# A change to a kernel

A Trainium2 kernel in Tile for eight cores. Each change is traced through the code before it is run; then its result is given, and at the end why.

## The inputs

From the reference program:

~~~python
D_MODEL = 1024
BATCH = 1
SEQ = 256
DEPTH = 1
GMLP_WIDTH = D_MODEL
GMLP_GROUPS = 4
GMLP_CHUNK = 128
N_HEADS = 8
HEAD_DIM = D_MODEL // N_HEADS
ATTN_WIDTH = N_HEADS * HEAD_DIM
MOBA_BLOCK = 256
MOBA_TOPK = 3
MOBA_QCHUNK = 16
N_EXPERTS = 32
TOP_K = 4
D_EXPERT = D_MODEL
SWIGLU_LIMIT = 7.0
SWIGLU_ALPHA = 1.702
MOE_BLOCK = 256
LN_EPS = 1e-5
DEEPNORM_ALPHA = (2 * DEPTH) ** 0.25
DEEPNORM_BETA = (8 * DEPTH) ** -0.25
IN_SPLITS = (GMLP_WIDTH, GMLP_WIDTH, ATTN_WIDTH, ATTN_WIDTH, ATTN_WIDTH, D_MODEL, D_MODEL)
IN_COLS = sum(IN_SPLITS)
kernel_name = "hybrid_gmlp_moba_moe_deepnorm"
_drawn_inputs = setup_float32
def setup_float32(seed: int = 0) -> dict:
    key = jax.random.key(0)
    ks = jax.random.split(key, 24)
    f32 = jnp.float32
    def nrm(k, shape, scale):
        return jax.random.normal(k, shape, f32) * scale
    D, L, E, F = D_MODEL, DEPTH, N_EXPERTS, D_EXPERT
    C, G = GMLP_CHUNK, GMLP_GROUPS
    return {
        "x": nrm(ks[0], (BATCH, SEQ, D), 1.0),
        "ln_in_g": 1.0 + nrm(ks[1], (D,), 0.02),
        "ln_in_b": nrm(ks[2], (D,), 0.02),
        "w_in": nrm(ks[3], (L, D, IN_COLS), D ** -0.5),
        "gmlp_ln_g": 1.0 + nrm(ks[4], (L, GMLP_WIDTH), 0.02),
        "gmlp_ln_b": nrm(ks[5], (L, GMLP_WIDTH), 0.02),
        "w_spatial": nrm(ks[6], (L, G, C, C), C ** -0.5),
        "b_spatial": 1.0 + nrm(ks[7], (L, G, C), 0.02),
        "w_branch_a": nrm(ks[8], (L, GMLP_WIDTH, D), GMLP_WIDTH ** -0.5),
        "w_branch_b": nrm(ks[9], (L, ATTN_WIDTH, D), ATTN_WIDTH ** -0.5),
        "w_out": nrm(ks[10], (L, D, D), DEEPNORM_BETA * D ** -0.5),
        "ln_mix_g": 1.0 + nrm(ks[11], (L, D), 0.02),
        "ln_mix_b": nrm(ks[12], (L, D), 0.02),
        "w_router": nrm(ks[13], (L, D, E), D ** -0.5),
        "b_router": nrm(ks[14], (L, E), 0.01),
        "w_up": nrm(ks[15], (L, E, D, 2 * F), D ** -0.5),
        "b_up": nrm(ks[16], (L, E, 2 * F), 0.01),
        "w_down": nrm(ks[17], (L, E, F, D), DEEPNORM_BETA * F ** -0.5),
        "b_down": nrm(ks[18], (L, E, D), 0.01),
        "ln_ffn_g": 1.0 + nrm(ks[19], (L, D), 0.02),
        "ln_ffn_b": nrm(ks[20], (L, D), 0.02),
    }
def setup_float32(seed=0):
    import zlib
    import numpy as np
    out = dict(_drawn_inputs(seed))
    spreads = {}
    factors = {'gmlp_ln_g': 74.075,
     'gmlp_ln_b': 79.767,
     'b_spatial': 58.538,
     'b_router': 3.477,
     'b_up': 8.0,
     'b_down': 8.0,
     'ln_ffn_g': 23.04,
     'ln_ffn_b': 23.807}
    for name, (base, spread) in spreads.items():
        noise = np.random.default_rng([zlib.crc32(name.encode()), seed]).standard_normal(out[name].shape)
        drawn = base * np.exp(spread * noise) if base else spread * noise
        out[name] = __import__('jax').numpy.asarray(drawn.astype(out[name].dtype))
    for name, factor in factors.items():
        out[name] = (out[name] * factor).astype(out[name].dtype)
    return out
def setup_inputs():
    return {k: jnp.asarray(v).astype(jnp.bfloat16) for k, v in setup_float32(0).items()}
~~~

## The kernel

This version passes the check below. Parts that the changes do not touch are left out, as marked.

~~~python
from concourse import mybir
import concourse.bass as bass
C8 = ("core_a", "core_b", "hbm")
C4 = ("core_a", "core_b")
GROUPS = [list(range(8))]
BF = mybir.dt.bfloat16
FH = mybir.dt.float16
F32 = mybir.dt.float32
I32 = mybir.dt.int32
ALU = mybir.AluOpType
ACTF = mybir.ActivationFunctionType
ET = mybir.EngineType
AX = mybir.AxisListType
EPS = 1e-5
ALPHA = 2.0 ** 0.25
YS = 1.0 / 64.0
DEPTH = 4
NWARM = 13
def input_shard_spec():
    return {
        "gmlp_ln_g": (None, C8),
        "gmlp_ln_b": (None, C8),
        "w_spatial": (None, C4, None, None),
        "b_spatial": (None, C4, None),
        "w_branch_a": (None, None, C8),
        "w_branch_b": (None, None, C8),
        "w_out": (None, C8, None),
        "w_up": (None, C8, None, None),
        "b_up": (None, C8, None),
        "w_down": (None, C8, None, None),
        "b_down": (None, C8, None),
    }
def kernel(tc, ins, outs):
    nc = tc.nc
    v, s, g, pe, sy = nc.vector, nc.scalar, nc.gpsimd, nc.tensor, nc.sync
    with (
        tc.sbuf_pool(name="wts", bufs=1) as wp,
        tc.sbuf_pool(name="keep", bufs=1) as kp,
        tc.sbuf_pool(name="work", bufs=2) as rp,
        tc.psum_pool(name="ps", bufs=1) as pp,
    ):
        _body(tc, nc, v, s, g, pe, sy, wp, kp, rp, pp, ins, outs)
def _body(tc, nc, v, s, g, pe, sy, wp, kp, rp, pp, ins, outs):
    KB = 1024
    def PA():
        return pp.tile([128, 512], F32, name="pa", tag="A", bufs=4)
    def PB(dt=F32):
        return pp.tile([128, 2048 // mybir.dt.size(dt)], dt, name="pb", tag="B", bufs=4)
    def K(shape, dt, name):
        return kp.tile(shape, dt, name=name)
    def nbytes(shape, dt):
        n = mybir.dt.size(dt)
        for d in shape[1:]:
            n *= d
        return (n + 31) // 32 * 32
    off = [144 * KB]
    off2 = [144 * KB]
    def EA(shape, dt, name):
        off[0] -= nbytes(shape, dt)
        assert off[0] >= 96 * KB, off[0]
        return wp.tile(shape, dt, name=name, offset=off[0])
    def EB(shape, dt, name):
        off2[0] -= nbytes(shape, dt)
        assert off2[0] >= 124 * KB, off2[0]
        return wp.tile(shape, dt, name=name, offset=off2[0])
    pid = nc.partition_id(engines=[ET.SP, ET.Pool])
    xt = [EA([128, 1024], BF, f"x{t}") for t in range(2)]
    xh = [EA([128, 1024], FH, f"xh{t}") for t in range(2)]
    x = ins["x"][0]
    for t in range(2):
        sy.dma_start(out=xt[t][:], in_=x[t * 128:(t + 1) * 128, :])
    rows = EA([81, 128], BF, "rows")
    NT = 7
    win = [EA([128, 8, 128], BF, f"win{i}") for i in range(NT)]
    wb = EA([128, 8, 128], BF, "wb")
    xo = EA([128, 256], BF, "xo")
    def xo_load(t):
        sy.dma_start(
            out=xo[t * 64:(t + 1) * 64, :],
            in_=x[bass.ds(pid * 16 + t * 128, 16), :].rearrange("p (q c) -> q p c", q=4),
        )
    xo_load(0)
    sy.dma_start(out=wb[:], in_=ins["w_branch_b"][0].rearrange("(p k) c -> p k c", k=8))
    s.dma_start(out=rows[0:8, :], in_=ins["ln_in_g"][:].rearrange("(k c) -> k c", c=128))
    s.dma_start(out=rows[8:16, :], in_=ins["ln_in_b"][:].rearrange("(k c) -> k c", c=128))
    s.dma_start(out=rows[16:80, :], in_=ins["b_up"][0].rearrange("e (j c) -> (e j) c", c=128))
    s.dma_start(out=rows[80:81, :], in_=ins["gmlp_ln_g"][:, :])
    wsp = EA([128, 128], BF, "wsp")
    crow = EA([1, 256], BF, "crow")
    grow = EA([4, 6, 256], BF, "grow")
    wr = EA([128, 8, 32], BF, "wr")
    br = EA([1, 32], BF, "br")
    bd = K([4, 1024], BF, "bd")
    wa = EA([128, 8, 128], BF, "wa")
    wo = EA([128, 1024], BF, "wo")
    s.dma_start(out=wr[:], in_=ins["w_router"][0].rearrange("(k p) e -> p k e", p=128))
    def grow_load(en, i):
        k = ("ln_in_g", "ln_in_b", "ln_mix_g", "ln_mix_b", "ln_ffn_g", "ln_ffn_b")[i]
        a = ins[k][:] if len(ins[k].shape) == 1 else ins[k][0]
        en.dma_start(out=grow[:, i, :], in_=a.rearrange("(q c) -> q c", q=4))
    wv = ins["w_in"][0].rearrange("(k p) (s c) -> p k s c", p=128, s=NT)
    for n, i in enumerate((1, 0, 2, 3, 4, 5, 6)):
        sy.dma_start(out=win[i][:], in_=wv[:, :, i, bass.ds(pid * 128, 128)])
        if n == 1:
            sy.dma_start(out=wsp[:], in_=ins["w_spatial"][0, 0])
        if n == 2:
            xo_load(1)
        if n in (4, 5):
            grow_load(sy, n)
    sy.dma_start(out=wa[:], in_=ins["w_branch_a"][0].rearrange("(p k) c -> p k c", k=8))
    sy.dma_start(out=wo[:], in_=ins["w_out"][0])
    ident = K([128, 128], FH, "ident")
    v.memset(ident[:], 0.0)
    g.affine_select(out=ident[:], in_=ident[:], compare_op=ALU.not_equal, fill=1.0, base=0, pattern=[[-1, 128]], channel_multiplier=1)
    identb = K([128, 128], BF, "identb")
    v.tensor_copy(out=identb[:], in_=ident[:])
    mhalf = K([128, 2], F32, "mhalf")
    v.memset(mhalf[:], -0.5)
    junk = K([128, 1], F32, "junk")
    v.memset(junk[:], 0.0)
    s.activation(out=junk[:], in_=junk[:], func=ACTF.Gelu)
    mneg = K([128, 128], BF, "mneg")
    v.memset(mneg[:], 0.0)
    g.affine_select(out=mneg[:], in_=mneg[:], compare_op=ALU.is_ge, fill=1e30, base=0, pattern=[[-1, 128]], channel_multiplier=1)
    g.dma_start(out=crow[0:1, 0:128], in_=ins["gmlp_ln_b"][:, :])
    g.dma_start(out=crow[0:1, 128:256], in_=ins["b_spatial"][0])
    for i in range(4):
        grow_load(g, i)
    g.dma_start(out=br[:], in_=ins["b_router"][:, :])
    g.dma_start(out=bd[:], in_=ins["b_down"][0])
    wz = wp.tile([128, 512], BF, name="wz", offset=0)
    v.memset(wz[:], 0.0)
    pw = PA()
    for _ in range(NWARM):
        pe.matmul(pw[:], lhsT=wz[:, 0:128], rhs=wz[:], start=True, stop=True)
    stream = []
    Wg, Wu, Wd = {}, {}, {}
    def pace():
        n = len(stream)
        if n > DEPTH:
            tc.add_manual_dep(
                stream[-1].ins,
                stream[n - 1 - DEPTH].ins.name,
                mybir.DependencyInfo(mybir.DependencyClass.Sync, mybir.DependencyReason.DATA),
                reason="pace",
            )
    def load_expert(e):
        base = (e % 3) * 48 * KB
        up = ins["w_up"][0, e].rearrange("(k p) (h c n) -> p k h c n", p=128, h=2, c=4)
        fine = e < 2
        for c in range(4):
            for h, W in ((0, Wg), (1, Wu)):
                t = wp.tile([128, 8, 256], BF, name=f"w{h}{e}_{c}", offset=base + (2 * c + h) * 4 * KB)
                W[e, c] = t
                for k in ((0, 4), (4, 8)) if fine else ((0, 8),):
                    stream.append(sy.dma_start(out=t[:, k[0]:k[1], :], in_=up[:, k[0]:k[1], h, c, :]))
                    pace()
        for i in range(4):
            t = wp.tile([128, 2, 1024], BF, name=f"wd{e}_{i}", offset=base + (32 + i * 4) * KB)
            for j in range(2):
                Wd[e, 2 * i + j] = t[:, j, :]
            for j in ((0, 1), (1, 2)) if fine or (e, i) == (3, 3) else ((0, 2),):
                stream.append(
                    sy.dma_start(
                        out=t[:, j[0]:j[1], :],
                        in_=ins["w_down"][0, e, i * 256 + j[0] * 128:i * 256 + j[1] * 128, :].rearrange("(j p) n -> p j n", p=128),
                    )
                )
                pace()
    st_m = K([128, 2, 2], F32, "st_m")
    st_r = K([128, 8, 4], F32, "st_r")
    ya_m = K([128, 256], FH, "ya_m")
    yb_m = K([128, 256], FH, "yb_m")
    ya_r = EA([128, 8, 256], FH, "ya_r")
    yb_r = EA([128, 8, 256], FH, "yb_r")
    p_m = EB([128, 2, 1024], FH, "p_m")
    p_r = K([128, 2, 1024], FH, "p_r")
# ... lines 178 to 180 left out
    G_r = K([128, 2, 4], F32, "G_r")
    f_r = p_r
    o_m = K([128, 256], BF, "o_m")
    o_r = h_r
    shared = [st_r, ya_r, yb_r, p_r, h_r, G_r]
    with tc.collective(replica_groups=GROUPS, shared_outs=[t[:] for t in shared], sems=14) as cc:
        sems = list(cc.sems)
        def xchg(dst, src, i, src_ap=None, **kw):
            inc = cc.remote_dma_broadcast_einops(
                dst[:], src[:] if src_ap is None else src_ap, remote_sem=sems[i], **kw)
            cc.wait_inc(sems[i], inc, acquire=[dst[:]])
        cols = K([128, 81], F32, "cols")
        ptr = PB(BF)
        pe.transpose(ptr[:, 0:81], rows[:], identb[0:81, 0:81])
        v.tensor_copy(out=cols[:], in_=ptr[:, 0:81])
        for _ in range(4):
            pe.matmul(pw[:], lhsT=wz[:, 0:128], rhs=wz[:], start=True, stop=True)
        hT = EA([128, 8, 2, 128], FH, "hT")
        for t in range(2):
            bs = rp.tile([128, 2, 6], F32, name="bs")
            for i in range(2):
                v.bn_stats(out=bs[:, i, :], in_=xt[t][:, i * 512:(i + 1) * 512])
            mv = rp.tile([128, 2], F32, name="mv")
            v.bn_aggr(out=mv[:], in_=bs[:])
            rs = rp.tile([128, 1], F32, name="rs")
            v.tensor_scalar(out=rs[:], in0=mv[:, 1:2], scalar1=EPS, scalar2=None, op0=ALU.add)
            g.tensor_tensor(out=rs[:], in0=rs[:], in1=mhalf[:, 0:1], op=ALU.pow)
            v.tensor_scalar(out=xh[t][:], in0=xt[t][:], scalar1=mv[:, 0:1], scalar2=rs[:], op0=ALU.subtract, op1=ALU.mult)
        pk = [PB(FH) for _ in range(2)]
        for t in range(2):
            for k in range(8):
                o = pk[k // 4][:].rearrange("p (k t n) -> p k t n", k=4, t=2)[:, k % 4, t, :]
                pe.transpose(o, xh[t][:, k * 128:(k + 1) * 128], ident[:])
        for k in range(8):
            o = hT[:, k].rearrange("p t n -> p (t n)")
            i = pk[k // 4][:].rearrange("p (k n) -> p k n", k=4)[:, k % 4, :]
            if k < 4:
                v.tensor_scalar(out=o, in0=i, scalar1=cols[:, k:k + 1], scalar2=cols[:, 8 + k:9 + k], op0=ALU.mult, op1=ALU.add)
            else:
                s.activation(out=o, in_=i, func=ACTF.Identity, bias=cols[:, 8 + k:9 + k], scale=cols[:, k:k + 1])
        def projT(i):
            p = PA()
            for k in range(8):
                pe.matmul(p[:, 0:256], lhsT=win[i][:, k, :], rhs=hT[:, k].rearrange("p t n -> p (t n)"), start=(k == 0), stop=(k == 7))
            return p
        def projN(i):
            p = PA()
            for t in range(2):
                for k in range(8):
                    pe.matmul(p[:, t * 128:(t + 1) * 128], lhsT=hT[:, k, t, :], rhs=win[i][:, k, :], start=(k == 0), stop=(k == 7))
            return p
        va = EA([128, 2, 128], F32, "va")
        p = projN(1)
        s.activation(out=va[:].rearrange("p t c -> p (t c)"), in_=p[:, 0:256], func=ACTF.Gelu)
        for t in range(2):
            bs = rp.tile([128, 6], F32, name="bs1")
# ... lines 237 to 248 left out
        p = projT(3)
        s.copy(out=kT[:], in_=p[:, 0:256])
        vt = EA([128, 2, 128], FH, "vt")
        p = projN(4)
        v.tensor_copy(out=vt[:].rearrange("p t c -> p (t c)"), in_=p[:, 0:256])
        sc = []
        for t in range(2):
            p = PB()
            pe.matmul(p[:, 0:128 * (t + 1)], lhsT=qT[:, t * 128:(t + 1) * 128], rhs=kT[:, 0:128 * (t + 1)], start=True, stop=False)
            pe.matmul(p[:, t * 128:t * 128 + 128], lhsT=identb[:], rhs=mneg[:], start=False, stop=True)
            sc.append(p)
        ex = EB([128, 2, 256], FH, "ex")
        D = EB([128, 2, 128], FH, "D")
        for t in range(2):
            n = 128 * (t + 1)
            mn = rp.tile([128, 1], F32, name="mn")
            v.tensor_reduce(out=mn[:], in_=sc[t][:, 0:n], axis=AX.X, op=ALU.min)
            sm = rp.tile([128, 1], F32, name="sm")
# ... lines 267 to 270 left out
        PT1 = EB([128, 128], FH, "PT1")
        p = PB()
        pe.matmul(p[:, 0:128], lhsT=ex[:, 0, 0:128], rhs=D[:, 0, :], start=True, stop=True)
        pe.matmul(p[:, 128:256], lhsT=ex[:, 1, 0:128], rhs=D[:, 1, :], start=True, stop=True)
        pe.matmul(p[:, 256:384], lhsT=ex[:, 1, 128:256], rhs=D[:, 1, :], start=True, stop=True)
        v.tensor_copy(out=PT0[:], in_=p[:, 0:256])
        v.tensor_copy(out=PT1[:], in_=p[:, 256:384])
        p = PB()
        pe.matmul(p[:, 0:256], lhsT=vt[:, 0, :], rhs=PT0[:], start=True, stop=False)
        pe.matmul(p[:, 128:256], lhsT=vt[:, 1, :], rhs=PT1[:], start=False, stop=True)
        v.tensor_copy(out=yb_m[:], in_=p[:, 0:256])
        xchg(yb_r, yb_m, 2, repeat="R (c k) f -> S (R c) k f", sizes={"k": 8})
        gts = []
        for i, scl in ((5, 0.5), (6, 0.5 * YS)):
# ... lines 285 to 287 left out
            v.tensor_scalar(out=th[:], in0=th[:], scalar1=1.0, scalar2=scl, op0=ALU.add, op1=ALU.mult)
            gts.append(th)
        g.affine_select(out=wsp[:], in_=wsp[:], compare_op=ALU.is_ge, fill=0.0, base=0, pattern=[[-1, 128]], channel_multiplier=1)
        p = PB(BF)
        pe.transpose(p[:, 0:128], wsp[:], identb[:])
        wT = EB([128, 128], BF, "wT")
        v.tensor_copy(out=wT[:], in_=p[:, 0:128])
        onec = K([128, 1], BF, "onec")
        v.memset(onec[:], 1.0)
        p = PB()
        pe.matmul(p[0:1, 0:128], lhsT=onec[:], rhs=wT[:], start=True, stop=True)
        rsum = K([1, 128], F32, "rsum")
        s.copy(out=rsum[:], in_=p[0:1, 0:128])
        crf = K([1, 256], F32, "crf")
        v.tensor_copy(out=crf[:], in_=crow[:])
        onef = K([1, 128], F32, "onef")
        v.memset(onef[:], 1.0)
        p = PB()
        pe.matmul(p[:, 0:128], lhsT=crf[0:1, 0:128], rhs=rsum[:], start=True, stop=False)
        pe.matmul(p[:, 0:128], lhsT=onef[:], rhs=crf[0:1, 128:256], start=False, stop=True)
        Rb = EB([128, 2, 128], F32, "Rb")
        for t in range(2):
            s.copy(out=Rb[:, t, :], in_=p[:, 0:128])
        mall = K([128, 2, 2], F32, "mall")
        v.tensor_reduce(out=mall[:].rearrange("p t m -> p (t m)"), in_=st_r[:].rearrange("p r f -> p f r"), axis=AX.X, op=ALU.add)
# ... lines 313 to 359 left out
        def ln_own(src, sq, gi, out, square=True):
            if square:
                xs = rp.tile([128, 256], FH, name="xs", bufs=1)
# ... lines 363 to 366 left out
            m2 = rp.tile([128, 1], F32, name="m2")
            v.tensor_scalar(out=m2[:], in0=p[:, 0:1], scalar1=p[:, 0:1], scalar2=-1.0, op0=ALU.mult, op1=ALU.mult)
            rs = rp.tile([128, 1], F32, name="rso")
            v.tensor_scalar(out=rs[:], in0=m2[:], scalar1=p[:, 1:2], scalar2=EPS, op0=ALU.add, op1=ALU.max)
            g.tensor_tensor(out=rs[:], in0=rs[:], in1=mhalf[:, 0:1], op=ALU.pow)
            xn = rp.tile([128, 256], F32, name="xn", bufs=1)
# ... lines 373 to 404 left out
        xchg(p_r, p_m, 3, rearrange="R (S p) t n -> S (R p) t n")
        def fold(src, parts=((0, 0), (0, 1), (1, 0), (1, 1)), p=None, first=True):
            p = PB() if p is None else p
            for t, a in parts:
                j = t * 2 + a
                for h_, bm in ((0, b0), (1, b1)):
                    q = 2 * a + h_
                    pe.matmul(
                        p[32 * j:32 * j + 32, 0:256], lhsT=bm[:], rhs=src[:, t, q * 256:(q + 1) * 256],
                        start=(first and h_ == 0), stop=(h_ == 1), skip_group_check=not first)
            return p
# ... lines 416 to 421 left out
        s.copy(out=h_m[:], in_=h2[:])
        inc = cc.remote_dma_broadcast_einops(
            h_r[:], h_m[:], remote_sem=sems[4], repeat="R (t q p) c -> S (R p) t (q c)", sizes={"t": 2, "q": 4})
        cc.wait_inc(sems[4], inc, acquire=[h_r[:]])
        p = PB()
        for i in range(2):
            pe.transpose(p[:, i * 128:(i + 1) * 128], h2[:, i * 128:(i + 1) * 128], identf[:])
        h2T = EB([128, 2, 4, 32], F32, "h2T")
        for i in range(2):
            (v.tensor_copy if i == 0 else s.copy)(
                out=h2T[:, i].rearrange("c q (t p) -> c t q p", t=2),
                in_=p[:, i * 128:(i + 1) * 128].rearrange("c (t q p) -> c t q p", t=2, q=4),
            )
        p = PB()
        for i in range(2):
            for q in range(4):
                pe.matmul(p[0:32, 0:32], lhsT=h2T[:, i, q, :], rhs=wrf[:, q * 2 + i, :], start=(q == 0 and i == 0), stop=False)
        pe.matmul(p[0:32, 0:32], lhsT=onef[0:1, 0:32], rhs=brf[:], start=False, stop=True)
        pw2 = PA()
        for _ in range(7):
            pe.matmul(pw2[:], lhsT=identb[:], rhs=h_r[:, 0, 0:512], start=True, stop=True)
        lg = K([32, 32], F32, "lg")
        v.tensor_copy(out=lg[:], in_=p[0:32, 0:32])
# ... lines 445 to 453 left out
        v.tensor_scalar(out=G_m[:], in0=eg[:], scalar1=gsum[:], scalar2=None, op0=ALU.mult)
        inc = cc.remote_dma_broadcast_einops(
            G_r[:], G_m[:], remote_sem=sems[5], rearrange="R (t p) (S e) -> S (R p) t e", sizes={"t": 2, "S": 8})
        cc.wait_inc(sems[5], inc, acquire=[G_r[:]])
        s.activation(out=junk[0:32, :], in_=eg[:, 0:1], func=ACTF.Silu)
        v.tensor_scalar(out=h2[:], in0=h2[:], scalar1=ALPHA, scalar2=None, op0=ALU.mult)
# ... lines 460 to 462 left out
        v.memset(uinc[:], 1.0)
        g.affine_select(out=uinc[:], in_=uinc[:], compare_op=ALU.is_ge, fill=0.0, base=0, pattern=[[1, 128]], channel_multiplier=-1)
        ones = K([128, 128], FH, "ones")
        v.memset(ones[:], 1.0)
        iota1 = K([128, 384], FH, "iota1")
        for o_ in (0, 64):
            g.iota(iota1[:, o_:384 if o_ else 64], pattern=[[1, 320 if o_ else 64]], base=1, channel_multiplier=0, allow_small_or_imprecise_dtypes=True)
        colu = K([128, 4, 8], F32, "colu")
        v.tensor_scalar(
# ... lines 472 to 475 left out
        ST = K([128, 2, 3, 256], FH, "ST")
        Dg = K([128, 2, 2, 128], FH, "Dg")
        A = K([128, 8, 320], FH, "actT")
        v.memset(A[:, :, 256:320], 0.0)
        ye0 = K([128, 512], BF, "ye0")
        ye = K([128, 2, 1024], BF, "ye")
        GG = [K([128, 2, 256], FH, f"gg{i}") for i in range(2)]
        RL = [K([128, 2, 256], FH, f"rl{i}") for i in range(2)]
        SG = [K([128, 2, 256], FH, f"sg{i}") for i in range(2)]
# ... lines 485 to 487 left out
        v.tensor_scalar(out=m[:], in0=G_r[:], scalar1=0.0, scalar2=None, op0=ALU.is_gt)
        ppos = PB()
        pe.matmul(ppos[:, 0:8], lhsT=uinc[:], rhs=m[:].rearrange("p t e -> p (t e)"), start=True, stop=False)
        pe.matmul(ppos[:, 4:8], lhsT=ones[:], rhs=m[:, 0, :], start=False, stop=True)
        pcnt = PB()
        for t in range(2):
            pe.matmul(pcnt[0:1, 0:4], lhsT=ones[:, 0:1], rhs=m[:, t, :], start=(t == 0), stop=(t == 1))
# ... lines 495 to 504 left out
        S = K([128, 4, 2, 384], BF, "S")
        def build_S(e):
            for t in range(2):
                v.tensor_scalar(out=S[:, e, t, :], in0=iota1[:], scalar1=pos[:, t, e:e + 1], scalar2=None, op0=ALU.is_equal)
        with tc.manual_schedule(engines={ET.PE, ET.Activation, ET.DVE, ET.Pool}):
            R1 = {}
            ENG = (("pe", pe, ET.PE), ("s", s, ET.Activation), ("v", v, ET.DVE))
            _, vals = nc.values_load_multi_w_load_instructions(
                ci[0:1, :], engines=[x_[2] for x_ in ENG], min_val=1, max_val=512,
                skip_runtime_bounds_check_because="the counts are clamped to 32..256 tokens and the widths are 1 or 512 by construction")
            def regs(e):
                for nm_, en, _et in ENG:
                    n = vals[e]
                    R1[nm_, "n", e] = en.shape_register(e)
                    en.move_shape([R1[nm_, "n", e]], [[(1, n)]])
                    if nm_ != "pe":
                        R1[nm_, "x", e] = en.shape_register(8 + e)
                        en.move_shape([R1[nm_, "x", e]], [[(1, n), (256, 2)]])
            def regs2(e):
                for b in (1, 2):
                    for nm_, en, _et in ENG:
                        R1[nm_, b, e] = en.shape_register(16 + 2 * e + b - 1)
                        en.move_shape([R1[nm_, b, e]], [[(1, vals[4 * b + e])]])
            def dyn(ap, who, kind, e):
                return ap.shape_from_register(R1[who, kind, e])
            def gather(e):
                for kk in range(4):
                    p = PB()
                    for k2 in range(2):
                        k = kk * 2 + k2
                        for t in range(2):
                            pe.matmul(
                                dyn(p[:, k2 * 256:(k2 + 1) * 256], "pe", "n", e), lhsT=h_r[:, t, k * 128:(k + 1) * 128],
                                rhs=dyn(S[:, e, t, 64:320], "pe", "n", e), start=(t == 0), stop=(t == 1))
                    o = XeT[e % 2][:, 2 * kk:2 * kk + 2, :]
                    i = p[:].rearrange("p (k n) -> p k n", k=2)
                    if kk % 2 == 0:
                        v.tensor_copy(out=dyn(o, "v", "x", e), in_=dyn(i, "v", "x", e))
                    else:
                        s.activation(out=dyn(o, "s", "x", e), in_=dyn(i, "s", "x", e), func=ACTF.Copy)
            def diag(e):
                for t in range(2):
                    v.tensor_scalar(out=Dg[:, e % 2, t, :], in0=ident[:], scalar1=Gs[:, t, e:e + 1], scalar2=None, op0=ALU.mult)
            def slots(e):
                p, q = PB(), PB()
                for t in range(2):
                    cs = slice(t * 128, (t + 1) * 128)
                    for o, lt in (
                        (p[:, cs], S[:, e, t, 0:128]),
                        (q[:, cs], S[:, e, t, 128:256]),
                        (q[:, 256 + t * 128:256 + (t + 1) * 128], S[:, e, t, 256:384]),
                    ):
                        pe.matmul(o, lhsT=lt, rhs=Dg[:, e % 2, t, :], start=True, stop=True)
                v.tensor_copy(out=ST[:, e % 2, 0, :], in_=p[:, 0:256])
                s.copy(out=ST[:, e % 2, 1:3, :].rearrange("p b n -> p (b n)"), in_=q[:])
            def fill(p, n):
                for _ in range(n):
                    pe.matmul(p[:], lhsT=identb[:], rhs=h_r[:, 0, 0:512], start=True, stop=True, skip_group_check=True)
            def up(e):
                pend = None
                def finish(c):
                    i = c % 2
                    v.tensor_scalar(out=dyn(RL[i][:], "v", "x", e), in0=dyn(RL[i][:], "v", "x", e), scalar1=14.0, scalar2=-6.0, op0=ALU.min, op1=ALU.add)
                    v.tensor_tensor(out=A[:, 2 * c:2 * c + 2, 0:256], in0=SG[i][:], in1=RL[i][:], op=ALU.mult)
                for c in range(4):
                    i = c % 2
                    pgu = []
                    for W in (Wg, Wu):
                        p = PB()
                        if e == 3:
                            fill(p, 1)
                        for jj in range(2):
                            for k in range(8):
                                pe.matmul(
                                    dyn(p[:, jj * 256:(jj + 1) * 256], "pe", "n", e),
                                    lhsT=W[e, c][:, k, jj * 128:(jj + 1) * 128],
                                    rhs=dyn(XeT[e % 2][:, k, :], "pe", "n", e), start=(k == 0), stop=(k == 7))
                        pgu.append(p)
                    for jj in range(2):
                        j = 2 * c + jj
                        v.tensor_scalar(
                            out=dyn(GG[i][:, jj, :], "v", "n", e), in0=dyn(pgu[0][:, jj * 256:(jj + 1) * 256], "v", "n", e),
                            scalar1=cols[:, 16 + e * 16 + j:17 + e * 16 + j], scalar2=7.0, op0=ALU.add, op1=ALU.min)
                    for jj in range(2):
                        j = 2 * c + jj
                        s.activation(
                            out=dyn(RL[i][:, jj, :], "s", "n", e), in_=dyn(pgu[1][:, jj * 256:(jj + 1) * 256], "s", "n", e),
                            func=ACTF.Relu, bias=colu[:, e, j:j + 1])
                    s.activation(out=dyn(SG[i][:], "s", "x", e), in_=dyn(GG[i][:], "s", "x", e), func=ACTF.Silu, scale=1.702)
                    if c == 0 and e < 3:
                        regs(e + 1)
                        regs2(e + 1)
                    if c == 2:
                        if e < 3:
                            gather(e + 1)
                        else:
                            combine(e - 1)
                            slots(e)
                    if pend is not None:
                        finish(pend)
                    pend = c
                finish(pend)
            def down(e):
                def first(p0, j):
                    for hh in range(2):
                        pe.matmul(p0[64 * hh:64 * hh + 64, :], lhsT=A[:, j, 0:64], rhs=Wd[e, j][:, hh * 512:(hh + 1) * 512], start=(j == 0), stop=(j == 7))
                def more(p, b, j, hh):
                    pe.matmul(
                        dyn(p[:], "pe", b, e), lhsT=A[:, j, 128 * b - 64:128 * b + 64],
                        rhs=dyn(Wd[e, j][:, hh * 512:(hh + 1) * 512], "pe", b, e), start=(j == 0), stop=(j == 7))
                def out_more(p, b, hh):
                    o, i = ye[:, b - 1, hh * 512:(hh + 1) * 512], p[:]
                    if hh == 0:
                        v.tensor_copy(out=dyn(o, "v", b, e), in_=dyn(i, "v", b, e))
                    else:
                        s.activation(out=dyn(o, "s", b, e), in_=dyn(i, "s", b, e), func=ACTF.Copy)
                if e < 3:
                    for b, hh in ((1, 0), (1, 1), (2, 0), (2, 1)):
                        p = PB()
                        for j in range(8):
                            more(p, b, j, hh)
                        out_more(p, b, hh)
                    p0 = PB()
                    for j in range(8):
                        first(p0, j)
                    v.tensor_copy(out=ye0[:], in_=p0[:])
                else:
                    p0 = [PB() for _ in range(2)]
                    q = [PB() for _ in range(2)]
                    for i in range(4):
                        for j in (2 * i, 2 * i + 1):
                            for hh in range(2):
                                more(q[hh], 1, j, hh)
                        for j in (2 * i, 2 * i + 1):
                            for n in range(2):
                                for hh in range(2):
                                    c0 = hh * 512 + n * 256
                                    pe.matmul(
                                        p0[n][64 * hh:64 * hh + 64, 0:256], lhsT=A[:, j, 0:64],
                                        rhs=Wd[e, j][:, c0:c0 + 256], start=(j == 0), stop=(j == 7))
                    for hh in range(2):
                        out_more(q[hh], 1, hh)
                    s.copy(out=ye0[:, 0:256], in_=p0[0][:, 0:256])
                    v.tensor_copy(out=ye0[:, 256:512], in_=p0[1][:, 0:256])
                    for hh in range(2):
                        p = PB()
                        for j in range(8):
                            more(p, 2, j, hh)
                        out_more(p, 2, hh)
            def combine(e):
                def main(t):
                    for hh in range(2):
                        pe.matmul(
                            Y[t][hh][:], lhsT=ST[64 * hh:64 * hh + 64, e % 2, 0, t * 128:(t + 1) * 128],
                            rhs=ye0[64 * hh:64 * hh + 64, :], start=False, stop=False, skip_group_check=True)
                def rest(t):
                    for b in (1, 2):
                        for hh in range(2):
                            pe.matmul(
                                dyn(Y[t][hh][:], "pe", b, e), lhsT=ST[:, e % 2, b, t * 128:(t + 1) * 128],
                                rhs=dyn(ye[:, b - 1, hh * 512:(hh + 1) * 512], "pe", b, e),
                                start=False, stop=(e == 3 and b == 2), skip_group_check=True)
                main(0)
                rest(0)
                main(1)
                rest(1)
            regs(0)
            build_S(0)
            gather(0)
            v.tensor_copy(out=G16[:], in_=G_r[:])
            v.tensor_scalar(out=Gs[:], in0=G_r[:], scalar1=1.0 / 1.702, scalar2=None, op0=ALU.mult)
            for e in range(1, 4):
                build_S(e)
            regs2(0)
            p = PB(FH)
            for t in range(2):
                pe.transpose(p[0:4, t * 128:(t + 1) * 128], G16[:, t, :], ident[:])
            GT = K([4, 256], FH, "GT")
            s.copy(out=GT[:], in_=p[0:4, 0:256])
            diag(0)
            slots(0)
            Y = [[PA() for _ in range(2)] for _ in range(2)]
            for e in range(4):
                up(e)
                if e == 0:
                    for t in range(2):
                        for hh in range(2):
                            pe.matmul(Y[t][hh][:], lhsT=GT[:, t * 128:(t + 1) * 128], rhs=bd[:, hh * 512:(hh + 1) * 512], start=True, stop=False, skip_group_check=True)
                if 0 < e < 3:
                    combine(e - 1)
                if 0 < e < 3:
                    slots(e)
                if e < 3:
                    diag(e + 1)
                down(e)
            combine(3)
        f_m = [[wp.tile([128, 512], FH, name=f"f_m{t}{hh}", offset=(48 + 2 * t + hh) * KB) for hh in range(2)] for t in range(2)]
        for t in range(2):
            for hh in (1, 0):
                if hh:
                    s.copy(out=f_m[t][hh][:], in_=Y[t][hh][:])
                else:
                    v.tensor_copy(out=f_m[t][hh][:], in_=Y[t][hh][:])
                o = f_r[:, t, hh * 512:(hh + 1) * 512]
                inc = cc.remote_dma_broadcast_einops(
                    o, f_m[t][hh][:], remote_sem=sems[6 + 2 * t + hh], rearrange="R (S p) n -> S (R p) n")
                cc.wait_inc(sems[6 + 2 * t + hh], inc, acquire=[o])
        sq2 = K([128, 2], F32, "sq2")
        pf = [PB() for _ in range(2)]
        for p in pf:
            pe.matmul(p[:, 0:256], lhsT=identf[:], rhs=h2[:], start=True, stop=False, skip_group_check=True)
        for t in range(2):
            for hh in (1, 0):
                for p in pf:
                    fold(f_r, ((t, hh),), p, False)
        xs = rp.tile([128, 256], FH, name="xs", bufs=1)
        s.activation(out=xs[:], in_=pf[1][:, 0:256], func=ACTF.Square, accum_out=sq2[:, 1:2])
        v.tensor_reduce(out=sq2[:, 0:1], in_=pf[0][:, 0:256], axis=AX.X, op=ALU.add)
        ln_own(pf[0][:, 0:256], sq2, 2, o_m[:], False)
        for t in range(2):
            for hh in range(2):
                o = o_r[:, t, hh * 512:(hh + 1) * 512]
                j = t * 64 + hh * 32
                inc = cc.remote_dma_broadcast_einops(
                    o, o_m[j:j + 32, :], remote_sem=sems[10 + 2 * t + hh],
                    repeat="R (q p) c -> S (R p) (q c)", sizes={"q": 2})
                cc.wait_inc(sems[10 + 2 * t + hh], inc, acquire=[o])
    for t in range(2):
        for hh in range(2):
            cs = slice(hh * 512, (hh + 1) * 512)
            sy.dma_start(out=outs[0][0, t * 128:(t + 1) * 128, cs], in_=o_r[:, t, cs])
~~~

## The check

Each version is built for the chip and then run in the instruction-level simulator with its race detector on. The run must end, and the outputs must be finite and agree with the reference within bounds. A version can fail by a data race, a semaphore race, a deadlock, NaN or inf, wrong values, a read of memory that it has not written, or a refusal by the build. The simulator fills memory that was never written with NaN and refuses most reads of bytes that still belong to an earlier tile. Tile gives a tile its slot at its first write; tiles of one tag take their slots in the order in which the code first writes them, while other ready work may be reordered; a deadlock over slots is found when the kernel is built.

## Change 1, to the kernel above

~~~diff
--- before.py
+++ after.py
@@ -79,8 +79,6 @@
             out=xo[t * 64:(t + 1) * 64, :],
             in_=x[bass.ds(pid * 16 + t * 128, 16), :].rearrange("p (q c) -> q p c", q=4),
         )
-    xo_load(0)
-    sy.dma_start(out=wb[:], in_=ins["w_branch_b"][0].rearrange("(p k) c -> p k c", k=8))
     s.dma_start(out=rows[0:8, :], in_=ins["ln_in_g"][:].rearrange("(k c) -> k c", c=128))
     s.dma_start(out=rows[8:16, :], in_=ins["ln_in_b"][:].rearrange("(k c) -> k c", c=128))
     s.dma_start(out=rows[16:80, :], in_=ins["b_up"][0].rearrange("e (j c) -> (e j) c", c=128))
@@ -93,6 +91,7 @@
     bd = K([4, 1024], BF, "bd")
     wa = EA([128, 8, 128], BF, "wa")
     wo = EA([128, 1024], BF, "wo")
+    s.dma_start(out=wb[:], in_=ins["w_branch_b"][0].rearrange("(p k) c -> p k c", k=8))
     s.dma_start(out=wr[:], in_=ins["w_router"][0].rearrange("(k p) e -> p k e", p=128))
     def grow_load(en, i):
         k = ("ln_in_g", "ln_in_b", "ln_mix_g", "ln_mix_b", "ln_ffn_g", "ln_ffn_b")[i]
@@ -103,8 +102,8 @@
         sy.dma_start(out=win[i][:], in_=wv[:, :, i, bass.ds(pid * 128, 128)])
         if n == 1:
             sy.dma_start(out=wsp[:], in_=ins["w_spatial"][0, 0])
-        if n == 2:
-            xo_load(1)
+        if n in (1, 2):
+            xo_load(n - 1)
         if n in (4, 5):
             grow_load(sy, n)
     sy.dma_start(out=wa[:], in_=ins["w_branch_a"][0].rearrange("(p k) c -> p k c", k=8))
@@ -155,11 +154,23 @@
                 for k in ((0, 4), (4, 8)) if fine else ((0, 8),):
                     stream.append(sy.dma_start(out=t[:, k[0]:k[1], :], in_=up[:, k[0]:k[1], h, c, :]))
                     pace()
+        if e == 3:
+            for hh in range(2):
+                for i in range(2):
+                    t = wp.tile([128, 4, 512], BF, name=f"wd{e}_{hh}{i}", offset=base + (32 + (2 * hh + i) * 4) * KB)
+                    src = ins["w_down"][0, e, i * 512:(i + 1) * 512, hh * 512:(hh + 1) * 512].rearrange("(j p) n -> p j n", p=128)
+                    for j in range(4):
+                        Wd[e, 4 * i + j, hh] = t[:, j, :]
+                    for j in ((0, 2), (2, 4)) if hh and i else ((0, 4),):
+                        stream.append(sy.dma_start(out=t[:, j[0]:j[1], :], in_=src[:, j[0]:j[1], :]))
+                        pace()
+            return
         for i in range(4):
             t = wp.tile([128, 2, 1024], BF, name=f"wd{e}_{i}", offset=base + (32 + i * 4) * KB)
             for j in range(2):
-                Wd[e, 2 * i + j] = t[:, j, :]
-            for j in ((0, 1), (1, 2)) if fine or (e, i) == (3, 3) else ((0, 2),):
+                for hh in range(2):
+                    Wd[e, 2 * i + j, hh] = t[:, j, hh * 512:(hh + 1) * 512]
+            for j in ((0, 1), (1, 2)) if fine else ((0, 2),):
                 stream.append(
                     sy.dma_start(
                         out=t[:, j[0]:j[1], :],
@@ -571,8 +582,8 @@
                     pgu = []
                     for W in (Wg, Wu):
                         p = PB()
-                        if e == 3:
-                            fill(p, 1)
+                        if e == 3 and c:
+                            fill(p, 3)
                         for jj in range(2):
                             for k in range(8):
                                 pe.matmul(
@@ -604,70 +615,76 @@
                         finish(pend)
                     pend = c
                 finish(pend)
+            def more(e, p, b, j, hh):
+                pe.matmul(
+                    dyn(p[:], "pe", b, e), lhsT=A[:, j, 128 * b - 64:128 * b + 64],
+                    rhs=dyn(Wd[e, j, hh], "pe", b, e), start=(j == 0), stop=(j == 7))
             def down(e):
-                def first(p0, j):
-                    for hh in range(2):
-                        pe.matmul(p0[64 * hh:64 * hh + 64, :], lhsT=A[:, j, 0:64], rhs=Wd[e, j][:, hh * 512:(hh + 1) * 512], start=(j == 0), stop=(j == 7))
-                def more(p, b, j, hh):
-                    pe.matmul(
-                        dyn(p[:], "pe", b, e), lhsT=A[:, j, 128 * b - 64:128 * b + 64],
-                        rhs=dyn(Wd[e, j][:, hh * 512:(hh + 1) * 512], "pe", b, e), start=(j == 0), stop=(j == 7))
-                def out_more(p, b, hh):
+                for b, hh in ((1, 0), (1, 1), (2, 0), (2, 1)):
+                    p = PB()
+                    for j in range(8):
+                        more(e, p, b, j, hh)
                     o, i = ye[:, b - 1, hh * 512:(hh + 1) * 512], p[:]
                     if hh == 0:
                         v.tensor_copy(out=dyn(o, "v", b, e), in_=dyn(i, "v", b, e))
                     else:
                         s.activation(out=dyn(o, "s", b, e), in_=dyn(i, "s", b, e), func=ACTF.Copy)
-                if e < 3:
-                    for b, hh in ((1, 0), (1, 1), (2, 0), (2, 1)):
-                        p = PB()
-                        for j in range(8):
-                            more(p, b, j, hh)
-                        out_more(p, b, hh)
-                    p0 = PB()
-                    for j in range(8):
-                        first(p0, j)
-                    v.tensor_copy(out=ye0[:], in_=p0[:])
-                else:
-                    p0 = [PB() for _ in range(2)]
-                    q = [PB() for _ in range(2)]
-                    for i in range(4):
-                        for j in (2 * i, 2 * i + 1):
-                            for hh in range(2):
-                                more(q[hh], 1, j, hh)
-                        for j in (2 * i, 2 * i + 1):
-                            for n in range(2):
-                                for hh in range(2):
-                                    c0 = hh * 512 + n * 256
-                                    pe.matmul(
-                                        p0[n][64 * hh:64 * hh + 64, 0:256], lhsT=A[:, j, 0:64],
-                                        rhs=Wd[e, j][:, c0:c0 + 256], start=(j == 0), stop=(j == 7))
+                p0 = PB()
+                for j in range(8):
                     for hh in range(2):
-                        out_more(q[hh], 1, hh)
-                    s.copy(out=ye0[:, 0:256], in_=p0[0][:, 0:256])
-                    v.tensor_copy(out=ye0[:, 256:512], in_=p0[1][:, 0:256])
-                    for hh in range(2):
-                        p = PB()
-                        for j in range(8):
-                            more(p, 2, j, hh)
-                        out_more(p, 2, hh)
+                        pe.matmul(p0[64 * hh:64 * hh + 64, :], lhsT=A[:, j, 0:64], rhs=Wd[e, j, hh], start=(j == 0), stop=(j == 7))
+                v.tensor_copy(out=ye0[:], in_=p0[:])
+            f_m = [[wp.tile([128, 512], FH, name=f"f_m{t}{hh}", offset=(48 + 2 * t + hh) * KB) for hh in range(2)] for t in range(2)]
+            def send_half(hh):
+                for t in range(2):
+                    if t:
+                        s.copy(out=f_m[t][hh][:], in_=Y[t][hh][:])
+                    else:
+                        v.tensor_copy(out=f_m[t][hh][:], in_=Y[t][hh][:])
+                for t in (1, 0):
+                    o = f_r[:, t, hh * 512:(hh + 1) * 512]
+                    inc = cc.remote_dma_broadcast_einops(
+                        o, f_m[t][hh][:], remote_sem=sems[6 + 2 * t + hh], rearrange="R (S p) n -> S (R p) n")
+                    cc.wait_inc(sems[6 + 2 * t + hh], inc, acquire=[o])
+            def down_half(hh):
+                e = 3
+                p0 = PB()
+                q = [PB() for _ in range(2)]
+                for i in range(2):
+                    if i == 0:
+                        fill(p0, 3)
+                    for j in range(4 * i, 4 * i + 4):
+                        for b in (1, 2):
+                            more(e, q[b - 1], b, j, hh)
+                        for n in range(2):
+                            pe.matmul(
+                                p0[64 * n:64 * n + 64, 0:256], lhsT=A[:, j, 0:64],
+                                rhs=Wd[e, j, hh][:, n * 256:(n + 1) * 256], start=(j == 0), stop=(j == 7))
+                s.copy(out=ye0[:, hh * 256:(hh + 1) * 256], in_=p0[:, 0:256])
+                for b in (1, 2):
+                    v.tensor_copy(
+                        out=dyn(ye[:, b - 1, hh * 512:(hh + 1) * 512], "v", b, e), in_=dyn(q[b - 1][:], "v", b, e))
+                for t in range(2):
+                    for n in range(2):
+                        pe.matmul(
+                            Y[t][hh][:, n * 256:(n + 1) * 256], lhsT=ST[64 * n:64 * n + 64, e % 2, 0, t * 128:(t + 1) * 128],
+                            rhs=ye0[64 * n:64 * n + 64, hh * 256:(hh + 1) * 256], start=False, stop=False, skip_group_check=True)
+                    rest(e, t, hh)
+                send_half(hh)
+            def rest(e, t, hh):
+                for b in (1, 2):
+                    pe.matmul(
+                        dyn(Y[t][hh][:], "pe", b, e), lhsT=ST[:, e % 2, b, t * 128:(t + 1) * 128],
+                        rhs=dyn(ye[:, b - 1, hh * 512:(hh + 1) * 512], "pe", b, e),
+                        start=False, stop=(e == 3 and b == 2), skip_group_check=True)
             def combine(e):
-                def main(t):
+                for t in range(2):
                     for hh in range(2):
                         pe.matmul(
                             Y[t][hh][:], lhsT=ST[64 * hh:64 * hh + 64, e % 2, 0, t * 128:(t + 1) * 128],
                             rhs=ye0[64 * hh:64 * hh + 64, :], start=False, stop=False, skip_group_check=True)
-                def rest(t):
-                    for b in (1, 2):
-                        for hh in range(2):
-                            pe.matmul(
-                                dyn(Y[t][hh][:], "pe", b, e), lhsT=ST[:, e % 2, b, t * 128:(t + 1) * 128],
-                                rhs=dyn(ye[:, b - 1, hh * 512:(hh + 1) * 512], "pe", b, e),
-                                start=False, stop=(e == 3 and b == 2), skip_group_check=True)
-                main(0)
-                rest(0)
-                main(1)
-                rest(1)
+                    for hh in range(2):
+                        rest(e, t, hh)
             regs(0)
             build_S(0)
             gather(0)
@@ -696,25 +713,15 @@
                     slots(e)
                 if e < 3:
                     diag(e + 1)
-                down(e)
-            combine(3)
-        f_m = [[wp.tile([128, 512], FH, name=f"f_m{t}{hh}", offset=(48 + 2 * t + hh) * KB) for hh in range(2)] for t in range(2)]
-        for t in range(2):
-            for hh in (1, 0):
-                if hh:
-                    s.copy(out=f_m[t][hh][:], in_=Y[t][hh][:])
-                else:
-                    v.tensor_copy(out=f_m[t][hh][:], in_=Y[t][hh][:])
-                o = f_r[:, t, hh * 512:(hh + 1) * 512]
-                inc = cc.remote_dma_broadcast_einops(
-                    o, f_m[t][hh][:], remote_sem=sems[6 + 2 * t + hh], rearrange="R (S p) n -> S (R p) n")
-                cc.wait_inc(sems[6 + 2 * t + hh], inc, acquire=[o])
+                    down(e)
+            for hh in range(2):
+                down_half(hh)
         sq2 = K([128, 2], F32, "sq2")
         pf = [PB() for _ in range(2)]
         for p in pf:
             pe.matmul(p[:, 0:256], lhsT=identf[:], rhs=h2[:], start=True, stop=False, skip_group_check=True)
-        for t in range(2):
-            for hh in (1, 0):
+        for hh in range(2):
+            for t in (1, 0):
                 for p in pf:
                     fold(f_r, ((t, hh),), p, False)
         xs = rp.tile([128, 256], FH, name="xs", bufs=1)
~~~

### Trace

1. The hunks in diff order.
   - `xo_load(0)` moves behind `win[0]`.
   - The `wb` load moves from the SP queue to the ACT queue, after the `rows` loads.
   - `load_expert(3)` gets w_down tiles split by output column half, `[128, 4, 512]`, at base + 32..48 KB. The `Wd` keys gain an `hh` index for all experts.
   - In `up(3)`, `fill` goes from 1 to 3 matmuls and is skipped at c = 0.
   - `down` keeps only the e < 3 form, and `more` moves out with an `e` argument.
   - `f_m` and the sends move into `manual_schedule`, as `send_half`.
   - `down_half(hh)` is new. It uses `p0`, `q[0]`, `q[1]` (tag B), `ye0`, `ye`, and the `Y[t][hh]` banks (tag A).
   - `rest` becomes per `(e, t, hh)`, and `combine` is reordered inside.
   - The last loop calls `down_half(0)` and `down_half(1)` in place of `down(3)` and `combine(3)`.
   - The final fold walks hh first, then t = 1, 0.

2. Startup loads. `xo_load(n - 1)` at n = 1 and 2 gives t = 0 and t = 1, so `xo` rows 0..63 and 64..127 are both written once. `wb` still has one writer, `s.dma_start(out=wb[:]...)`, and `ins["w_branch_b"]` keeps its rearrangement. A plain load from ACT is legal. No EA call moved, so the offsets are unchanged. This closes.

3. Expert 3 weights. Does `Wd[3, 4*i + j, hh]` hold row block 4i + j? `src` starts at row i*512, and `"(j p) n -> p j n"` puts row i*512 + j*128 + p into `t[p, j]`. For i = 1, j = 2 that is row 768, block 6, as its key says. Bytes: 4*512*2 = 4096. The offsets are 32, 36, 40 and 44 KB for (hh, i) = (0,0), (0,1), (1,0), (1,1). They cover the same 16 KB as expert 0's w_down tiles, and each span coincides with one of those 4 KB tiles. For hh = i = 1, the pieces (0,2) and (2,4) cover all four j. Experts 0 to 2 get `t[:, j, hh*512:(hh+1)*512]`, the old slice. This closes.

4. Fillers. `fill(p, 3)` writes the whole bank with start=True and stop=True. The first real group then starts with `start=(k == 0)`, as does the jj = 1 group after jj = 0 has finished. `fill` reads `identb` and `h_r`, both written long before. No residue survives in the columns that the real groups write. At c = 0 no filler is needed, because k = 0 starts its own group. This closes.

5. `down_half(0)` PSUM use. `p0` is first written by `fill(p0, 3)`, then `q[0]` and `q[1]` by `more`. That is three of the four B slots. For hh = 1 the new `p0` takes a fourth slot or an older released one. The next two need tiles whose readers are the `s.copy` and the `v.tensor_copy` calls of hh = 0, and those depend only on matmuls issued earlier. No cycle appears. The two halves of `p0` are `p0[0:64, 0:256]` and `p0[64:128, 0:256]`, in different quadrants. With K = 128 in both they are column tiles, and each `start=(j == 0)` clears only its own quadrants. Within `q`, each bank has a single group over j = 0..7. This closes.

6. Data layout of `ye0`. `p0[64n + r, 0:256]` holds slot r for output columns hh*512 + n*256 onward, and `ye0[64n + r, hh*256 + c]` receives it. The combine reads `ye0[64*n:64*n + 64, hh*256:(hh+1)*256]` into `Y[t][hh][:, n*256:(n+1)*256]`, so the columns agree. Are the slot weights duplicated on both halves? `iota1` is 1..64 in columns 0:64 and 1..320 from column 64, so `S[..., 0:128]` holds slots 1..64 twice, and so does `ST[:, 1, 0, :]`. The arithmetic is right.

7. Which array rows do these combine matmuls use? The lines are `Y[t][hh][:, n * 256:(n + 1) * 256], lhsT=ST[64 * n:64 * n + 64, e % 2, 0, ...]`. For t = 0, hh = 0:
   - n = 0: operands start at partition 0, K = 64, row tile 0, output bank Y[0][0], columns 0..255, partitions 0..127.
   - n = 1: operands start at partition 64, K = 64, row tile 64, output the same bank Y[0][0], columns 256..511, partitions 0..127.

   The two are adjacent on PE. The older `main` instead paired row tile 64*hh with bank `Y[t][hh]`, so adjacent row tiles went to different banks. The retained `combine` still does.

8. Does anything order n = 1 behind n = 0's writes? The Trainium skill's tensor engine page says matmuls on distinct row groups run concurrently, with starts about 4 ns apart. Its PSUM page says different row tiles may not access one bank at the same time, and that software must synchronise them; disjoint columns do not help, since the conflict is by bank and quadrant. Tile gives two TensorE instructions on one bank queue order only, and that is not enough across row tiles. Both matmuls wait on the same things: `ye0` from `s.copy(out=ye0[:, hh * 256:...])`, `ST` from `slots(3)`, and the same `Y` bank. Once n = 0 may go, n = 1 may go as well. With 256 columns each, the two streams overlap for nearly their whole length. No instruction or semaphore lies between them. The pair recurs for t = 1 and for hh = 1, four times in all. This is an unordered bank conflict.

9. Is the same pattern met earlier anywhere? `combine(0)` writes Y[0][0] from row tile 0 and Y[0][1] from row tile 64, then `rest` with K = 128, which occupies all the row groups. For t = 1 the banks are Y[1][0] and Y[1][1]. The GT matmuls use row tile 0 only, with K = 4. The first same-bank pair of distinct row tiles with K = 64 in both is therefore in `down_half(0)`.

10. Dynamic widths. `more(e, q[b-1], b, ...)` uses the "pe" register of b, and the copy uses ("v", b, 3). `regs2(3)` ran in `up(2)` and makes it for all three engines. `rest` reads the same width from `ye`. `ye0` columns hh*256.. are written before they are read, and `combine(2)`'s reads of the old `ye0` are tracked. The VectorE copies read PSUM and write SBUF, which is legal. This closes.

11. Sends. `f_m` at 48..52 KB lies over expert 1's first up tile, whose last reader was `up(1)`. Both `Y[t][0]` copies follow their `rest`. The semaphores `sems[6 + 2*t + hh]` are 6 and 8 for hh = 0, then 7 and 9, each used once. The f_r halves match the keys. `f_r` aliases `p_r`, whose fold reads precede the h exchange that every peer needs before it can get this far. The final fold takes (t, hh) = (1,0), (0,0), (1,1), (0,1), covering all four pieces. How `wait_inc` is placed under manual scheduling is not shown, and no fault is taken from it.

12. Weighing. Weights, layout, slots and semaphores hold. The one fault is the pair of row tiles 0 and 64 writing one `Y` bank back to back in `down_half`, with no wait between them. It arises on every schedule, because the PE order is fixed there. The forecast is a PSUM bank conflict reported as a race. What doubt remains is whether the simulator observes overlap between two TensorE writes.

Verdict before the run: it fails with a data race (chance of passing: 19 in 100).

### Result

The version failed with a data race.

~~~text
concourse.bass_interp.WorkerRaceCondition: Worker process crashed during simulation: 1 (exit code 1), 2 (exit code 1), 3 (exit code 1), 4 (exit code 1), 5 (exit code 1), 6 (exit code 1), 7 (exit code 1), 8 (exit code 1)
Worker 1 raised bass_rust.PsumBankConflict: PSUM bank conflict (core 0): PE WRITE(pa_900) and the earlier PE WRITE(pa_900) both use PSUM bank 2, partitions 0-31, and nothing orders them: the earlier instruction is PE instruction #2019 and engine PE is only synchronized with PE instructions through #2017. PSUM collision: two Tensor Engine matmuls from different row tiles (stationary operands at SBUF partitions 0 and 64, tiling mode 64x128) write the same PSUM bank quadrant (partitions 0-127 and 0-127) without ordering. The PE array runs different row tiles of one tiling mode concurrently; on tr [cut]
Prior Instruction I-2064 :  PE Matmult wait:S[Activation_88]>=92 out=[dt.float32@pa_900_set:[[512, 128], [1, 256]]] in=[dt.bfloat16@ye0_744_set:[[512, 64], [1, 256]], dt.float16@ST_740_set+768:[[1536, 64], [1, 128]]] start_tensor_calc=False stop_tensor_calc=False tile_size=(64, 128) tile_position=(0, 0) ldweights=False  layer=timed_kernel
Current Instruction I-2065 :  PE Matmult out=[dt.float32@pa_900_set+256:[[512, 128], [1, 256]]] in=[dt.bfloat16@ye0_744_set+32768:[[512, 64], [1, 256]], dt.float16@ST_740_set+99072:[[1536, 64], [1, 128]]] start_tensor_calc=False stop_tensor_calc=False tile_size=(64, 128) tile_position=(64, 0) ldweights=False  update:S[PE_88]+=2 layer=timed_kernel
Prior Instruction Traceback:
File "kernel.py", line 42, in kernel
_body(tc, nc, v, s, g, pe, sy, wp, kp, rp, pp, ins, outs)
File "kernel.py", line 718, in _body
down_half(hh)
File "kernel.py", line 669, in down_half
pe.matmul(
~~~

## Trying a fix

Steps 7 and 8 found this fault: I-2064 and I-2065 are their n = 0 and n = 1 matmuls, row tiles (0, 0) and (64, 0), both writing `pa_900` in bank 2; PE is synchronized only through #2017, before #2019. Per-half row tiles cure all four pairs.

~~~diff
--- before.py
+++ after.py
@@ -657,17 +657,15 @@
                         for b in (1, 2):
                             more(e, q[b - 1], b, j, hh)
-                        for n in range(2):
-                            pe.matmul(
-                                p0[64 * n:64 * n + 64, 0:256], lhsT=A[:, j, 0:64],
-                                rhs=Wd[e, j, hh][:, n * 256:(n + 1) * 256], start=(j == 0), stop=(j == 7))
-                s.copy(out=ye0[:, hh * 256:(hh + 1) * 256], in_=p0[:, 0:256])
+                        pe.matmul(
+                            p0[64 * hh:64 * hh + 64, :], lhsT=A[:, j, 0:64],
+                            rhs=Wd[e, j, hh], start=(j == 0), stop=(j == 7))
+                s.copy(out=ye0[64 * hh:64 * hh + 64, :], in_=p0[64 * hh:64 * hh + 64, :])
                 for b in (1, 2):
                     v.tensor_copy(
                         out=dyn(ye[:, b - 1, hh * 512:(hh + 1) * 512], "v", b, e), in_=dyn(q[b - 1][:], "v", b, e))
                 for t in range(2):
-                    for n in range(2):
-                        pe.matmul(
-                            Y[t][hh][:, n * 256:(n + 1) * 256], lhsT=ST[64 * n:64 * n + 64, e % 2, 0, t * 128:(t + 1) * 128],
-                            rhs=ye0[64 * n:64 * n + 64, hh * 256:(hh + 1) * 256], start=False, stop=False, skip_group_check=True)
+                    pe.matmul(
+                        Y[t][hh][:], lhsT=ST[64 * hh:64 * hh + 64, e % 2, 0, t * 128:(t + 1) * 128],
+                        rhs=ye0[64 * hh:64 * hh + 64, :], start=False, stop=False, skip_group_check=True)
                     rest(e, t, hh)
                 send_half(hh)
~~~

Each `Y[t][hh]` now meets only row tile 64*hh among the half-height matmuls, exactly as in `combine`, and `rest` still uses all rows. Half hh fills 64 partitions by 512 columns of `p0` and `ye0`, which the combine reads back, so values agree. No tile or slot is added. The remaining risk is a fault that the early stop hid, chiefly the sends and `wait_inc` inside `manual_schedule`; their order looks acyclic. Chance of passing: 85 in 100.

The patched version passed the check.

The run confirms that one matmul per half, in row tile 64*hh and bank `Y[t][hh]`, clears the conflict, and that nothing behind it, the sends included, fails the check; the patched version was not run on a chip. The patch cures the fault. It gives up the paired column tiles of `p0` within a half: 64 partitions by 512 columns replace twice 64 by 256. The halves and early sends stay.

## Why change 1 failed

The deciding rule, in the message and in the Trainium skill's PSUM page, is that different row tiles may not write one bank at the same time and software must order them. Before the change, `main` tied row tile 64*hh to its own bank. A chip would meet this fault too: the page measured error 1004 for such writes at four or more fp32 columns, and these have 256.

The trace in hindsight. The forecast was right. Step 8 decided it, on the row tiles and bank that step 7 had worked out. The result settles the doubt of step 12: the simulator does report two TensorE writes. Step 11 left the placement of `wait_inc` open; it holds no engine itself, and the patched version passed with it unchanged.

To carry over. When a change, such as this split by output columns, lets matmuls from different row tiles of one tiling mode write the same PSUM bank and quadrant, check that something orders each such pair, since neither queue order nor disjoint columns keeps them apart.
